# A change to a kernel

A Trainium2 kernel in Tile. Each change is traced through the code before it is run; then its result is given, and at the end why.

## The inputs

From the reference program:

~~~python
D_MODEL = 1024
BATCH = 1
SEQ = 4096
DEPTH = 1
D_HYENA = 768
D_LRU = 768
D_MIX = D_HYENA + D_LRU
N_HYENA_GROUPS = 12
N_LRU_HEADS = 12
LRU_HEAD_DIM = D_LRU // N_LRU_HEADS
D_IN = 4 * D_HYENA + 2 * D_LRU
HYENA_SHORT_CONV = 3
LRU_CONV = 4
FILTER_EMB_DIM = 33
FILTER_BANDS = (FILTER_EMB_DIM - 1) // 2
FILTER_HIDDEN = 64
FILTER_TARGET = 1e-2
FAST_DECAY_PCT = 0.3
SLOW_DECAY_PCT = 1.5
MIN_DECAY = math.log(FILTER_TARGET) / FAST_DECAY_PCT
MAX_DECAY = math.log(FILTER_TARGET) / SLOW_DECAY_PCT
LRU_C = 8.0
EPS = 1e-6
kernel_name = "hymba_hyena_rglru_bidir_block"
_drawn_inputs = setup_inputs
def setup_inputs(seed: int = 0) -> dict:
    key = jax.random.key(seed)
    ks = iter(jax.random.split(key, 40))
    f32 = jnp.float32
    def nrm(shape, scale):
        return jax.random.normal(next(ks), shape, f32) * scale
    x = jax.random.normal(next(ks), (BATCH, SEQ, D_MODEL), f32)
    a_c = jax.random.uniform(next(ks), (DEPTH, 2, D_LRU), f32, 0.9, 0.999)
    a_base = a_c ** (1.0 / LRU_C)
    lru_lam = jnp.log(a_base) - jnp.log1p(-a_base)
    return {
        "x": x,
        "norm_g": 1.0 + nrm((DEPTH, D_MODEL), 0.02),
        "w_in": nrm((DEPTH, D_MODEL, D_IN), D_MODEL ** -0.5),
        "hy_conv_w": nrm((DEPTH, HYENA_SHORT_CONV, 3 * D_HYENA), HYENA_SHORT_CONV ** -0.5),
        "hy_conv_b": nrm((DEPTH, 3 * D_HYENA), 0.02),
        "flt_w1": nrm((DEPTH, FILTER_EMB_DIM, FILTER_HIDDEN), FILTER_EMB_DIM ** -0.5),
        "flt_b1": nrm((DEPTH, FILTER_HIDDEN), 0.02),
        "flt_f1": 1.0 + nrm((DEPTH, FILTER_HIDDEN), 0.02),
        "flt_w2": nrm((DEPTH, FILTER_HIDDEN, FILTER_HIDDEN), FILTER_HIDDEN ** -0.5),
        "flt_b2": nrm((DEPTH, FILTER_HIDDEN), 0.02),
        "flt_f2": 1.0 + nrm((DEPTH, FILTER_HIDDEN), 0.02),
        "flt_w3": nrm((DEPTH, FILTER_HIDDEN, FILTER_HIDDEN), FILTER_HIDDEN ** -0.5),
        "flt_b3": nrm((DEPTH, FILTER_HIDDEN), 0.02),
        "flt_f3": 1.0 + nrm((DEPTH, FILTER_HIDDEN), 0.02),
        "flt_w4": nrm((DEPTH, FILTER_HIDDEN, 2 * D_HYENA), FILTER_HIDDEN ** -0.5),
        "hy_skip": nrm((DEPTH, D_HYENA), 0.5),
        "lru_conv_w": nrm((DEPTH, LRU_CONV, D_LRU), LRU_CONV ** -0.5),
        "lru_conv_b": nrm((DEPTH, D_LRU), 0.02),
        "lru_wa": nrm((DEPTH, 2, N_LRU_HEADS, LRU_HEAD_DIM, LRU_HEAD_DIM), LRU_HEAD_DIM ** -0.5),
        "lru_ba": nrm((DEPTH, 2, D_LRU), 0.02),
        "lru_wx": nrm((DEPTH, 2, N_LRU_HEADS, LRU_HEAD_DIM, LRU_HEAD_DIM), LRU_HEAD_DIM ** -0.5),
        "lru_bx": nrm((DEPTH, 2, D_LRU), 0.02),
        "lru_lam": lru_lam,
        "hy_out_g": 1.0 + nrm((DEPTH, D_HYENA), 0.02),
        "lru_out_g": 1.0 + nrm((DEPTH, D_LRU), 0.02),
        "w_out": nrm((DEPTH, D_MIX, D_MODEL), D_MIX ** -0.5),
        "final_g": 1.0 + nrm((D_MODEL,), 0.02),
    }
def setup_inputs(seed=0):
    import zlib
    import numpy as np
    out = dict(_drawn_inputs(seed))
    spreads = {}
    factors = {'norm_g': 3.19,
     'hy_conv_b': 4.44,
     'flt_b1': 8.0,
     'flt_f1': 8.0,
     'flt_b2': 8.0,
     'flt_f2': 8.0,
     'flt_b3': 8.0,
     'flt_f3': 64.0,
     'lru_ba': 25.488,
     'lru_bx': 23.331,
     'hy_out_g': 35.928,
     'lru_out_g': 33.237,
     'final_g': 7.85}
    for name, (base, spread) in spreads.items():
        noise = np.random.default_rng([zlib.crc32(name.encode()), seed]).standard_normal(out[name].shape)
        drawn = base * np.exp(spread * noise) if base else spread * noise
        out[name] = __import__('jax').numpy.asarray(drawn.astype(out[name].dtype))
    for name, factor in factors.items():
        out[name] = (out[name] * factor).astype(out[name].dtype)
    return out
~~~

## The kernel

This version passes the check below. Parts that the changes do not touch are left out, as marked.

~~~python
import itertools
import math
from contextlib import ExitStack
import numpy as np
import concourse.bass as bass
import concourse.tile as tile
from concourse import mybir
from concourse.masks import make_identity
from concourse._compat import with_exitstack
F32 = mybir.dt.float32
F32R = mybir.dt.float32r
AF = mybir.ActivationFunctionType
ALU = mybir.AluOpType
PSUM = bass.MemoryType.PSUM
DRAM = bass.MemoryType.DRAM
P = 128
L = 4096
D = 1024
C = 768
CB = C // P
KT = D // P
TC = 512
KH = 2
NR = 3
NE = 3
NO = 8
LEAD = 3
NCH = L // TC
NX = 9
S1 = 1.0
S2 = 1.0
X1 = 10
X2 = 16
S3 = 1.6
WU = 0.5
WM = 0.27
WI = 2.2
AHEAD = 3
EPS = 1e-6
TWO_PI = 2.0 * math.pi
# ... lines 41 to 43 left out
MAGIC = 1.5 * 2.0 ** 23
PI_LO = 3.1415925
def shape_constants():
# ... lines 47 to 49 left out
    bands = np.linspace(1e-4, 15, 16, dtype=f)
    ang = (w[:, None] * bands[None, :]).astype(f).astype(np.float64)
    z = np.concatenate([t[:, None], np.cos(ang), -np.sin(ang)], 1).astype(f)
    zf = np.zeros((P, L), f)
    zf[:33] = z.T
    zf[64:97, 1:] = z[:0:-1].T
    tn = np.zeros((P, 64), f)
    tn[:64] = -t.reshape(64, 64)
    trev = np.ones(L, f)
    trev[1:] = t[:0:-1]
    tn[64:] = -trev.reshape(64, 64)
    lo, hi = math.log(1e-2) / 0.3, math.log(1e-2) / 1.5
    absd = np.abs(np.linspace(lo, hi, C, dtype=f))[None, :]
    pp = np.arange(128)[:, None].astype(np.float64)
    k1 = np.arange(64)[None, :].astype(np.float64)
    fa = np.zeros((128, 128))
# ... lines 66 to 69 left out
    tb = np.zeros((128, 65, 128))
    ib = np.zeros((128, 65, 128))
    for k in range(65):
        th = TWO_PI * ((j[:, None] * (k + 128 * j[None, :])) % 8192) / 8192
        c, s = np.cos(th), np.sin(th)
        if k == 0 or k == 64:
            r = 0 if k == 0 else 64
            tb[r:r + 64, k, :64] = c
            tb[r:r + 64, k, 64:] = -s
        else:
            tb[:64, k, :64] = c
            tb[:64, k, 64:] = -s
            tb[64:, k, :64] = s
            tb[64:, k, 64:] = c
        wre = np.concatenate([c.T, s.T], 1)
        wim = np.concatenate([-s.T, c.T], 1)
# ... lines 86 to 88 left out
        if k == 64:
            wre = np.concatenate([np.zeros((64, 64)), c.T], 1)
            wim = np.concatenate([np.zeros((64, 64)), -s.T], 1)
        ib[:64, k], ib[64:, k] = wre, wim
    p64 = np.arange(64)[None, :].astype(np.float64)
    kk = np.arange(64)[:, None].astype(np.float64)
    fi = np.zeros((128, 64))
    fi[:64] = 2 * np.cos(TWO_PI * kk * p64 / 128) / 8192
    fi[0] = 1.0 / 8192
    fi[64:] = -2 * np.sin(TWO_PI * kk * p64 / 128) / 8192
    fi[64] = np.cos(math.pi * p64[0]) / 8192
    return dict(c_zf=zf, c_tn=tn, c_absd=absd.astype(f), c_fa=fa.astype(f), c_tb=tb.astype(f),
                c_ib=ib.astype(f), c_fi=fi.astype(f))
@with_exitstack
def tile_hymba_block(ctx: ExitStack, tc: tile.TileContext, a: dict, out: bass.AP, dbg=None):
    nc = tc.nc
    dram = ctx.enter_context(tc.tile_pool(name="dram", bufs=1, space=DRAM))
    cst = ctx.enter_context(tc.tile_pool(name="cst", bufs=1))
    xs = [[dram.tile([P, KH, TC], F32, name=f"xs{n}_{h}") for h in range(KT // KH)] for n in range(NCH)]
    xb_d = [dram.tile([P, L], F32, name=f"xbd{b}") for b in range(CB)]
    ut_d = dram.tile([L, C], F32, name="utd")
    x0_d = [dram.tile([P, L], F32, name=f"x0d{b}") for b in range(CB)]
    yt_d = dram.tile([L, C], F32, name="ytd")
    yl_d = [dram.tile([P, L], F32, name=f"yld{b}") for b in range(CB)]
    yf_d = [dram.tile([P, L], F32, name=f"yfd{b}") for b in range(CB)]
    s_d = [dram.tile([2, CB, P, TC], F32, name=f"sd{n}") for n in range(NCH)]
    ef_d = dram.tile([2, 64, 64, C], F32, name="efd")
    eu_d = dram.tile([2, 64, 64, C], F32, name="eud")
    ey_d = dram.tile([2, 64, 64, C], F32, name="eyd")
    ident = cst.tile([P, P], F32, name="ident")
    make_identity(nc, ident)
    identr = cst.tile([P, P], F32R, name="identr")
    nc.vector.tensor_copy(identr, ident)
    def flip(dst, src):
        nc.tensor.transpose(dst.bitcast(F32R), src, identr)
    ones = cst.tile([P, 1], F32, name="ones")
    nc.vector.memset(ones, 1.0)
    epsb = cst.tile([P, 1], F32, name="epsb")
    nc.vector.memset(epsb, EPS)
    rn = cst.tile([P, CB], F32, name="rn")
    main = ctx.enter_context(tc.tile_pool(name="main", bufs=1))
    psm = ctx.enter_context(tc.tile_pool(name="psm", bufs=1, space=PSUM))
    psctx = ExitStack()
    pcfg = dict(pool=psctx.enter_context(tc.tile_pool(name="psa", bufs=1, space=PSUM)), aux=2, hi=0)
    right = ExitStack()
    xpool = right.enter_context(tc.tile_pool(name="xpool", bufs=1, side="right"))
    NW = 8
    def mm_ps():
        return psm.tile([P, TC], F32, name="mm", bufs=2)
    def aux_ps():
        return pcfg["pool"].tile([P, 2, 512], F32, name="aux", bufs=pcfg["aux"])
# ... lines 140 to 149 left out
    def load_params(gi, eng):
        rows = xpool.tile([P, KT, P], F32, name="s4", bufs=2)[:, 0, :]
        nc.vector.memset(rows, 0.0)
        cols = cst.tile([P, P], F32, name=f"cols{gi}")
        r0 = 0
        for name, src, n in groups[gi]:
# ... lines 156 to 160 left out
        ps = aux_ps()[:, 0, 0:P]
        nc.tensor.transpose(ps, rows, ident)
        nc.vector.tensor_copy(cols, ps)
    def prm(name, i):
        t, c0 = par[name]
        return t[:, c0 + i:c0 + i + 1]
    half_b = cst.tile([P, 24], F32, name="half_b")
    sp4 = cst.tile([P, 12], F32, name="sp4")
    nsp4 = cst.tile([P, 12], F32, name="nsp4")
    fb = cst.tile([P, 3], F32, name="fb")
    def derived_params():
# ... lines 172 to 174 left out
        t = lambda n: cst.tile([P, 12], F32, name="sp_" + n)
# ... lines 176 to 195 left out
    x0w = cst.tile([P, 24], F32, name="x0w")
    def scale_x0_conv():
        hcw, c0 = par["hcw"]
        for k in range(3):
            nc.vector.tensor_tensor(x0w[:, 6 * k:6 * k + 6], hcw[:, c0 + 18 * k + 6:c0 + 18 * k + 12], rn, ALU.mult)
        hcb, c0 = par["hcb"]
        nc.vector.tensor_tensor(x0w[:, 18:24], hcb[:, c0 + 6:c0 + 12], rn, ALU.mult)
    halo = cst.tile([P, 24, 3], F32, name="halo")
    nc.gpsimd.memset(halo, 0.0)
    def split_x(raw):
        x = xpool.tile([P, 2, TC], F32R, name="x", bufs=NX)
        if pcfg["hi"] == 0:
            nc.gpsimd.tensor_copy(x[:, 0], raw)
        else:
            nc.scalar.activation(x[:, 0], raw, AF.Copy)
        nc.vector.tensor_tensor(x[:, 1], raw, x[:, 0].bitcast(F32), ALU.subtract)
        return x
    def phase_x():
        tiles = []
        with tc.tile_pool(name="xp", bufs=1, side="right") as xp:
            for n in range(NCH):
                xt = [xp.tile([P, D], F32, name="xt", bufs=4) for _ in range(4)]
                ss = xp.tile([P, 2, 4], F32, name="ss", bufs=2)
                for q in range(4):
                    t0 = n * TC + q * P
                    nc.sync.dma_start(xt[q], a["x"][0, t0:t0 + P, :])
                    for h in range(2):
                        sq = pcfg["pool"].tile([P, TC], F32, name="xt", bufs=1)
                        nc.scalar.activation(sq, xt[q][:, h * TC:(h + 1) * TC], AF.Square, accum_out=ss[:, h, q:q + 1])
                rt = xp.tile([P, 4], F32, name="rt", bufs=2)
# ... lines 226 to 228 left out
                for q in range(4):
                    nc.vector.tensor_scalar(xt[q], xt[q], rt[:, q:q + 1], None, op0=ALU.mult)
                chunk = []
                for kt in range(KT):
                    ps = pcfg["pool"].tile([P, TC], F32, name="xt", bufs=1)
                    for q in range(4):
                        nc.tensor.transpose(ps[:, q * P:(q + 1) * P], xt[q][:, kt * P:(kt + 1) * P], ident)
                    g = prm("ng", kt)
                    if kt % KH == 0:
                        raw = xpool.tile([P, KH, TC], F32, name="xraw", bufs=NR)
                    nc.scalar.activation(raw[:, kt % KH], ps, AF.Copy, scale=g)
                    chunk.append(split_x(raw[:, kt % KH]))
                    if kt % KH == KH - 1:
                        nc.sync.dma_start(xs[n][kt // KH], raw)
                yield chunk
    def load_x(n):
        chunk = []
        for h in range(KT // KH):
            raw = xpool.tile([P, KH, TC], F32, name="xraw", bufs=NR)
            nc.sync.dma_start(raw, xs[n][h])
            chunk += [split_x(raw[:, i]) for i in range(KH)]
        return chunk
    def load_w(e, i):
        stg = xpool.tile([P, KT, P], F32, name="s4", bufs=2)
        nc.sync.dma_start(stg, a["w_in"][0][:, e * P:(e + 1) * P].rearrange("(k p) e -> p k e", p=P))
        if i >= NW and "wx" not in pcfg:
            pcfg["wx"] = right.enter_context(tc.tile_pool(name="wx", bufs=1, side="right"))
        w = main.tile([P, 2, KT, P], F32R, name="w", bufs=NW) if i < NW else \
            pcfg["wx"].tile([P, 2, KT, P], F32R, name="w", bufs=2)
        nc.vector.tensor_copy(w[:, 0], stg)
        nc.vector.tensor_tensor(w[:, 1], stg, w[:, 0].bitcast(F32), ALU.subtract)
        return w
    def inproj(passes, chunks):
        nxt = next(chunks)
        wt = [load_w(e, i) for i, e in enumerate(passes[0])]
        for pi, es in enumerate(passes):
            after = passes[pi + 1] if pi + 1 < len(passes) else []
            wn = []
            for n in range(NCH):
                x = nxt
                for i, (e, w) in enumerate(zip(es, wt)):
                    if i == AHEAD and n + 1 < NCH:
                        nxt = next(chunks) if pi == 0 else load_x(n + 1)
                    if i == AHEAD and n + 1 == NCH and after:
                        nxt = load_x(0)
                    ps = mm_ps()
                    for kt in range(KT):
                        nc.tensor.matmul(ps, lhsT=w[:, 0, kt, :], rhs=x[kt][:, 0], start=kt == 0, stop=False)
                        nc.tensor.matmul(ps, lhsT=w[:, 0, kt, :], rhs=x[kt][:, 1], start=False, stop=False)
                        nc.tensor.matmul(ps, lhsT=w[:, 1, kt, :], rhs=x[kt][:, 0], start=False, stop=kt == KT - 1)
                    consume(n, e, ps)
                    if n + 1 == NCH:
                        if i == 0:
                            next(chunks, None)
                        wn += [load_w(f, i + k) for k, f in enumerate(after[i:] if i + 1 == len(es) else after[i:i + 1])]
                    yield
            wt = wn
    def conv(n, hi, ps, w, b):
        K = len(w)
        last = n == NCH - 1
        R = xpool.tile([P, TC + 8], F32, name="raw", bufs=2)
        nc.gpsimd.tensor_copy(R[:, 0:K - 1], halo[:, hi, 0:K - 1])
        nc.scalar.activation(R[:, K - 1:K - 1 + TC], ps, AF.Copy)
        if last:
            nc.gpsimd.memset(R[:, K - 1 + TC:TC + 2 * K - 3], 0.0)
        else:
            nc.gpsimd.tensor_copy(halo[:, hi, 0:K - 1], R[:, TC:TC + K - 1])
        skip = K - 2 if n == 0 else 0
        N = TC + (K - 2 if last else 0)
        y = xpool.tile([P, TC + 8], F32, name="cv", bufs=3)
        if pcfg["hi"] == 0:
            nc.gpsimd.tensor_scalar(y[:, :N], R[:, 0:N], w[0], b, op0=ALU.mult, op1=ALU.add)
        else:
            nc.scalar.activation(y[:, :N], R[:, 0:N], AF.Identity, scale=w[0], bias=b)
        for k in range(1, K):
            nc.vector.scalar_tensor_tensor(y[:, :N], R[:, k:k + N], w[k], y[:, :N], op0=ALU.mult, op1=ALU.add)
        return y, skip, N, n * TC - (K - 2)
    def store_conv(res, dst):
        y, skip, N, t0 = res
        nc.sync.dma_start(dst[:, t0 + skip:t0 + N], y[:, skip:N])
    hold = {}
    def store_u(b, res):
        y, skip, N, t0 = res
        dst = ut_d[:, b * P:(b + 1) * P]
        ps = pcfg["pool"].tile([P, 4, P], F32, name="tp", bufs=1)
        for q in range(4):
            nc.tensor.transpose(ps[:, q, :], y[:, q * P:(q + 1) * P], ident)
        th = xpool.tile([P, 4, P], F32, name="ut", bufs=2)
        nc.scalar.activation(th, ps, AF.Copy)
        if skip:
            nc.sync.dma_start(dst[0:P - 1], th[1:, 0, :])
            nc.sync.dma_start(dst[P - 1:4 * P - 1].rearrange("(q t) c -> t q c", t=P), th[:, 1:, :])
        else:
            nc.sync.dma_start(dst[t0:t0 + TC].rearrange("(q t) c -> t q c", t=P), th)
        if N > TC:
            ps = pcfg["pool"].tile([P, 4, P], F32, name="tp", bufs=1)
            nc.tensor.transpose(ps[0:1, 0, :], y[:, TC:TC + 1], ident)
            th = xpool.tile([P, 4, P], F32, name="ut", bufs=2)
            nc.scalar.activation(th[0:1, 0], ps[0:1, 0], AF.Copy)
            nc.sync.dma_start(dst[L - 1:L], th[0:1, 0])
    def consume(n, e, ps):
        if 24 <= e < 30:
            i = e - 24
            store_conv(conv(n, 18 + i, ps, [prm("lcw", 6 * k + i) for k in range(4)], prm("lcb", i)), xb_d[i])
        elif e < 18:
            if 6 <= e < 12:
                r = conv(n, e, ps, [x0w[:, 6 * k + e - 6:6 * k + e - 5] for k in range(3)], x0w[:, 12 + e:13 + e])
            else:
                r = conv(n, e, ps, [prm("hcw", 18 * k + e) for k in range(3)], prm("hcb", e))
            if e < 6:
                hold[e] = r
            elif e < 12:
                store_conv(r, x0_d[e - 6])
            else:
                y, N = r[0], r[2]
                nc.vector.tensor_tensor(y[:, :N], y[:, :N], hold.pop(e - 12)[0][:, :N], ALU.mult)
                store_u(e - 12, r)
        else:
            g = xpool.tile([P, TC + 8], F32, name="cv", bufs=3)
            nc.scalar.activation(g[:, :TC], ps, AF.Silu)
            r, i = (0, e - 18) if e < 24 else (1, e - 30)
            nc.sync.dma_start(s_d[n][r, i], g[:, :TC])
    def phase_lru():
        T = 1024
        NT = L // T
        with tc.tile_pool(name="lru", bufs=1) as lp:
            for b in range(CB):
                wg = lp.tile([P, 4, P], F32, name="wg")
# ... lines 357 to 362 left out
                for d in range(2):
# ... lines 364 to 367 left out
                    for pair in (order[0:2], order[2:4]):
                        part = []
                        for n in pair:
                            sl = slice(n * T, (n + 1) * T)
                            xb = lp.tile([P, T], F32, name="xb", bufs=2)
                            nc.sync.dma_start(xb, xb_d[b][:, sl])
                            aa = lp.tile([P, T], F32, name="aa", bufs=3)
                            bb = lp.tile([P, T], F32, name="bb", bufs=3)
                            th = lp.tile([P, T], F32, name="th", bufs=2)
                            m2 = lp.tile([P, T], F32, name="m2", bufs=2)
                            for gi, t in enumerate((th, bb)):
                                ps = aux_ps()
                                for h in range(2):
                                    nc.tensor.matmul(ps[:, h], lhsT=wg[:, 2 * d + gi, :], rhs=xb[:, h * 512:(h + 1) * 512],
                                                     start=True, stop=True)
                                nc.scalar.activation(t, ps.rearrange("p h t -> p (h t)"), AF.Tanh, scale=0.5,
                                                     bias=half_b[:, 12 * gi + c:12 * gi + c + 1])
                            nc.scalar.activation(aa, th, AF.Exp, scale=col(nsp4), bias=col(nsp4))
                            nc.scalar.activation(th, th, AF.Tanh, scale=col(sp4), bias=col(sp4))
                            nc.vector.tensor_tensor(m2, aa, aa, ALU.mult)
                            nc.vector.scalar_tensor_tensor(m2, m2, 1.0, th, op0=ALU.add, op1=ALU.mult)
                            nc.vector.scalar_tensor_tensor(bb, bb, 1.0, xb, op0=ALU.add, op1=ALU.mult)
                            part.append((n, sl, aa, bb, m2))
                            yield
                        for _, _, _, _, m2 in part:
                            nc.scalar.activation(m2, m2, AF.Sqrt, scale=0.25)
                        for n, sl, aa, bb, m2 in part:
# ... lines 395 to 398 left out
                            if d == 0:
                                ini = 0.0 if prev is None else prev[:, T - 1:T]
                                nc.vector.tensor_tensor_scan(bb, aa, bb, ini, op0=ALU.mult, op1=ALU.add)
                                nc.sync.dma_start(yf_d[b][:, sl], bb)
                            else:
                                hf = lp.tile([P, T], F32, name="hf", bufs=1)
                                nc.sync.dma_start(hf, yf_d[b][:, sl])
                                ini = 0.0 if prev is None else prev[:, 0:1]
                                nc.vector.tensor_tensor_scan(bb[:, ::-1], aa[:, ::-1], bb[:, ::-1], ini,
                                                             op0=ALU.mult, op1=ALU.add)
                                nc.gpsimd.tensor_tensor(hf, hf, bb, ALU.add)
                                nc.sync.dma_start(yl_d[b][:, sl], hf)
                            prev = bb
                        yield
    def split(dst, src):
        nc.scalar.activation(dst[:, 0], src, AF.Copy)
        nc.vector.tensor_tensor(dst[:, 1], src, dst[:, 0].bitcast(F32), ALU.subtract)
    def mm3(ps, lhs, rhs):
        for h in range(2):
            for i, (x, y) in enumerate(((0, 0), (0, 1), (1, 0))):
                nc.tensor.matmul(ps[:, h, :NH], lhsT=lhs[:, x], rhs=rhs[:, y, h * NH:(h + 1) * NH], start=i == 0, stop=i == 2)
    NH = 384
    def hv(t):
        return t[:, :, 0:NH]
    def cv2(t):
        return t.rearrange("p (h c) -> p h c", h=2)
    def phase_filter():
        with ExitStack() as st:
            hid = []
            for i in range(2):
                t = st.enter_context(tc.tile_pool(name=f"hid{i}", bufs=1)).tile([P, 2048], F32, name=f"hid{i}")
                nc.sync.dma_start(t, a["c_zf"][:, i * 2048:(i + 1) * 2048])
                hid.append(t)
            yield
            with tc.tile_pool(name="flm", bufs=1) as fm:
                T = 1024
                for li, (nm, kk_) in enumerate((("w1", 33), ("w2", 64), ("w3", 64))):
                    wb = fm.tile([P, P], F32, name="b" + nm)
                    nc.vector.memset(wb, 0.0)
                    nc.sync.dma_start(wb[0:kk_, 0:64], a["flt_" + nm][0])
                    nc.sync.dma_start(wb[64:64 + kk_, 64:], a["flt_" + nm][0])
                    for n in range(L // T):
                        hc = hid[n // 2][:, n % 2 * T:(n % 2 + 1) * T]
                        ps = aux_ps()
                        for q in range(2):
                            nc.tensor.matmul(ps[:, q], lhsT=wb, rhs=hc[:, q * 512:(q + 1) * 512], start=True, stop=True)
                        ar = fm.tile([P, T], F32, name="ar", bufs=2)
                        nc.scalar.activation(ar, ps.rearrange("p h t -> p (h t)"), AF.Identity, scale=prm(f"f{li + 1}", 0),
                                             bias=fb[:, li:li + 1])
                        kk = fm.tile([P, T], F32, name="kk", bufs=2)
# ... lines 449 to 456 left out
            fw = st.enter_context(tc.tile_pool(name="flt", bufs=1))
            w4 = fw.tile([P, 2, C], F32R, name="w4")
            w4f = fw.tile([P, C], F32, name="win", bufs=2)
# ... lines 460 to 462 left out
            absd = fw.tile([P, C], F32, name="absd")
            nc.sync.dma_start(absd, a["c_absd"].partition_broadcast(P)[:, 0, :])
            tn = fw.tile([P, 64], F32, name="tn")
            nc.sync.dma_start(tn, a["c_tn"])
            faf = fw.tile([P, C], F32, name="win", bufs=2)[:, 0:P]
            nc.sync.dma_start(faf, a["c_fa"])
            fa = fw.tile([P, 2, P], F32R, name="fa")
            split(fa, faf)
            lhs = []
            for i in range(2):
                t = fw.tile([P, 2, 64], F32, name=f"lh{i}")
                nc.gpsimd.memset(t, 0.0)
                lhs.append(t)
            acc = fw.tile([P, C], F32, name="acc")
# ... lines 477 to 479 left out
            for j in list(range(1, 64)) + [0]:
# ... lines 481 to 485 left out
                lr = fw.tile([P, 2, P], F32R, name="lr", bufs=2)
# ... lines 487 to 489 left out
                win = fw.tile([P, C], F32, name="win", bufs=2)
# ... lines 491 to 493 left out
                kw = fw.tile([P, C], F32, name="kw", bufs=3)
# ... lines 495 to 497 left out
                if j == 0:
# ... lines 499 to 503 left out
                    skr = fw.tile([P, C], F32, name="win", bufs=2)[0:1]
# ... lines 505 to 510 left out
                kr = fw.tile([P, 2, C], F32R, name="kr", bufs=1)
# ... lines 512 to 517 left out
    def phase_u():
        JB = 2
        with tc.tile_pool(name="uu", bufs=1) as up:
            f0 = up.tile([P, P], F32, name="f0")
            nc.sync.dma_start(f0[0:64], a["c_fa"][0:64])
            nc.sync.dma_start(f0[64:], a["c_fa"][0:64])
            fu = up.tile([P, 2, P], F32R, name="fu")
            nc.vector.tensor_copy(fu[:, 0], f0)
            nc.vector.tensor_tensor(fu[:, 1], f0, fu[:, 0].bitcast(F32), ALU.subtract)
            ev = eu_d.rearrange("r k j c -> (r k) j c")
            uv = ut_d.rearrange("(p j) c -> p j c", j=64)
            for g in range(64 // JB):
                ui = up.tile([64, JB, C], F32, name="uin", bufs=3)
                nc.sync.dma_start(ui, uv[:, g * JB:(g + 1) * JB, :])
                t = up.tile([P, JB, C], F32R, name="ut", bufs=2)
                nc.vector.tensor_copy(t[0:64], ui)
                nc.vector.tensor_tensor(t[64:], ui, t[0:64].bitcast(F32), ALU.subtract)
                stg = up.tile([P, JB, C], F32, name="ustg", bufs=3)
                for j in range(JB):
                    ps = aux_ps()
                    for h in range(2):
                        for w in range(2):
                            nc.tensor.matmul(ps[:, h, :NH], lhsT=fu[:, w], rhs=t[:, j, h * NH:(h + 1) * NH],
                                             start=w == 0, stop=w == 1)
                    nc.scalar.activation(cv2(stg[:, j]), hv(ps), AF.Copy)
                nc.sync.dma_start(ev[:, g * JB:(g + 1) * JB, :], stg)
                yield WU
    sgn = cst.tile([P, 1], F32, name="sgn")
    nc.vector.memset(sgn[0:64], -1.0)
    nc.vector.memset(sgn[64:], 1.0)
    def phase_mid():
        with tc.tile_pool(name="mid", bufs=1) as mp:
            def load(src, s, name):
                t = mp.tile([P, C], F32, name=name, bufs=3)
                nc.sync.dma_start(t, src[:, s].rearrange("r j c -> r j c"))
                return t
            def tabs(k):
                r = []
                for nm in ("c_tb", "c_ib"):
                    t = mp.tile([P, P], F32, name=nm, bufs=3)
                    nc.sync.dma_start(t, a[nm][:, k, :])
                    r.append(t)
                return r
            def dft(w, t):
                ps = aux_ps()
                for h in range(2):
                    nc.tensor.matmul(ps[:, h, :NH], lhsT=w, rhs=t[:, h * NH:(h + 1) * NH], start=True, stop=True)
                return hv(ps)
            def spectrum(ef, eu, tb):
                ph = dft(tb, ef)
                ha = mp.tile([P, C], F32, name="ha", bufs=2)
                hb = mp.tile([P, C], F32, name="hb", bufs=2)
                nc.scalar.activation(cv2(ha)[0:64], ph[0:64], AF.Copy)
                nc.vector.tensor_copy(cv2(ha)[64:], ph[0:64])
                nc.scalar.activation(cv2(hb)[64:], ph[64:], AF.Copy)
                nc.scalar.activation(cv2(hb)[0:64], ph[64:], AF.Copy)
                pu = dft(tb, eu)
                us = mp.tile([P, C], F32, name="us", bufs=2)
                nc.scalar.activation(cv2(us)[0:64], pu[64:], AF.Copy)
                nc.vector.tensor_copy(cv2(us)[64:], pu[0:64])
                r = mp.tile([P, C], F32, name="r", bufs=2)
                nc.vector.tensor_tensor(cv2(r), pu, cv2(ha), ALU.mult)
                nc.gpsimd.tensor_tensor(us, us, hb, ALU.mult)
                nc.vector.scalar_tensor_tensor(r, us, sgn, r, op0=ALU.mult, op1=ALU.add)
                return r
            def inverse(terms, s):
                ps = aux_ps()
                for h in range(2):
                    for m, (w, t) in enumerate(terms):
                        nc.tensor.matmul(ps[:, h, :NH], lhsT=w, rhs=t[:, h * NH:(h + 1) * NH], start=m == 0,
                                         stop=m == len(terms) - 1)
                o = mp.tile([P, C], F32, name="o", bufs=2)
                nc.scalar.activation(cv2(o), hv(ps), AF.Copy)
                nc.sync.dma_start(ey_d[:, s].rearrange("r j c -> r j c"), o)
            pend = None
            for k in range(64):
                ef, eu = load(ef_d, k, "ef"), load(eu_d, k, "eu")
                terms = []
                for kk in ((0, 64) if k == 0 else (k,)):
                    tb, ib = tabs(kk)
                    terms.append((ib, spectrum(ef, eu, tb)))
                    yield WM
                if pend is not None:
                    inverse(*pend)
                yield WM
                pend = (terms, k)
            inverse(*pend)
    def phase_iy():
        with tc.tile_pool(name="iy", bufs=1) as ip:
            fz = ip.tile([P, 2, P], F32, name="fz")
            nc.vector.memset(fz, 0.0)
            for i in range(2):
                nc.sync.dma_start(fz[:, i, 64 * i:64 * i + 64], a["c_fi"])
            fi = ip.tile([P, 2, 2, P], F32R, name="fi")
            nc.vector.tensor_copy(fi[:, 0], fz)
            nc.vector.tensor_tensor(fi[:, 1], fz, fi[:, 0].bitcast(F32), ALU.subtract)
            ev = ey_d.rearrange("r k j c -> (r k) j c")
            yv = yt_d.rearrange("(p j) c -> j p c", j=64)
            for g in range(32):
                e = ip.tile([P, 2, C], F32, name="e", bufs=NE)
                nc.sync.dma_start(e, ev[:, 2 * g:2 * g + 2, :])
                es = ip.tile([P, 2, 2, C], F32R, name="es", bufs=2)
                nc.scalar.activation(es[:, 0], e, AF.Copy)
                nc.vector.tensor_tensor(es[:, 1], e, es[:, 0].bitcast(F32), ALU.subtract)
                ps = aux_ps()
                for h in range(2):
                    m = 0
                    for i in range(2):
                        for fp, ep in ((0, 0), (0, 1), (1, 0)):
                            nc.tensor.matmul(ps[:, h, :NH], lhsT=fi[:, fp, i], rhs=es[:, ep, i, h * NH:(h + 1) * NH],
                                             start=m == 0, stop=m == 5)
                            m += 1
                o = ip.tile([P, C], F32, name="yo", bufs=3)
                nc.scalar.activation(cv2(o), hv(ps), AF.Copy)
                for i in range(2):
                    nc.sync.dma_start(yv[2 * g + i], o[64 * i:64 * i + 64])
                yield WI
    def phase_out():
        T = 256
        NM = L // T
        with tc.tile_pool(name="oa", bufs=1) as oa, tc.tile_pool(name="ob", bufs=1, side="right") as ob:
            os_ = {}
            wos = {}
            gfin = []
            def load_wo(i):
                stg = oa.tile([P, D], F32, name="ostg", bufs=1)
                nc.sync.dma_start(stg, a["w_out"][0, i * P:(i + 1) * P, :])
                g = prm("hog", i) if i < CB else prm("log", i - CB)
                w = (main.tile([P, 2, KT, P], F32R, name="w", bufs=NW) if len(wos) < NW
                     else ob.tile([P, 2, KT, P], F32R, name=f"w{i}")).rearrange("p h k e -> p h (k e)")
                nc.scalar.activation(w[:, 0], stg, AF.Copy, scale=g)
                nc.vector.scalar_tensor_tensor(w[:, 1], stg, g, w[:, 0].bitcast(F32), op0=ALU.mult, op1=ALU.subtract)
                wos[i] = w
            def prepare(m, r):
                sl = slice(m * T, (m + 1) * T)
                if m not in os_:
                    os_[m] = []
                    for q in range(2):
                        o = ob.tile([P, D], F32, name="o", bufs=NO)
                        nc.sync.dma_start(o, a["x"][0, m * T + q * P:m * T + (q + 1) * P, :])
                        os_[m].append(o)
                S = oa.tile([P, CB, T], F32, name="S", bufs=2)
                t0 = m * T % TC
                nc.sync.dma_start(S, s_d[m * T // TC][r].rearrange("i p t -> p i t")[:, :, t0:t0 + T])
                y = oa.tile([P, CB, T], F32, name="y", bufs=2)
                for b in range(CB):
                    nc.sync.dma_start(y[:, b, :], (x0_d, yl_d)[r][b][:, sl])
                if r == 0:
                    for q in range(2):
                        yt = ob.tile([P, C], F32R, name="yt", bufs=3)
                        nc.sync.dma_start(yt.bitcast(F32), yt_d[m * T + q * P:m * T + (q + 1) * P, :])
                        for h in range(2):
                            ps = mm_ps()[:, :NH].rearrange("p (b t) -> p b t", t=P)
                            for b in range(3):
                                flip(ps[:, b], yt[:, (3 * h + b) * P:(3 * h + b + 1) * P])
                            v = y[:, 3 * h:3 * h + 3, q * P:(q + 1) * P]
                            nc.vector.tensor_tensor(v, ps, v, ALU.mult)
                nc.vector.tensor_tensor(S, S, y, ALU.mult)
                nc.scalar.activation(y, y, AF.Square)
                A = oa.tile([P, 2, CB, T], F32R, name="A", bufs=2)
                nc.scalar.activation(A[:, 0], S, AF.Copy)
                nc.vector.tensor_tensor(A[:, 1], S, A[:, 0].bitcast(F32), ALU.subtract)
                sy = ob.tile([P, T], F32, name="sy", bufs=2)
                nc.vector.tensor_reduce(sy, y.rearrange("p b t -> p t b"), axis=mybir.AxisListType.X, op=ALU.add)
                pss = mm_ps()[:, 0:2]
                for q in range(2):
                    nc.tensor.matmul(pss[:, q:q + 1], lhsT=sy[:, q * P:(q + 1) * P], rhs=ones, start=True, stop=True)
                rr = ob.tile([P, 2], F32, name="rr", bufs=4)
                nc.scalar.activation(rr, pss, AF.Sqrt, scale=1.0 / C, bias=epsb)
                nc.vector.reciprocal(rr, rr)
                return A, rr
            def project(m, r, A, rr):
                for q in range(2):
                    ps = aux_ps()
                    for h in range(2):
                        sl = slice(h * 512, (h + 1) * 512)
                        for b in range(CB):
                            w = wos[r * CB + b]
                            ht, lt = A[:, 0, b, q * P:(q + 1) * P], A[:, 1, b, q * P:(q + 1) * P]
                            nc.tensor.matmul(ps[:, h], lhsT=ht, rhs=w[:, 0, sl], start=b == 0, stop=False)
                            nc.tensor.matmul(ps[:, h], lhsT=ht, rhs=w[:, 1, sl], start=False, stop=False)
                            nc.tensor.matmul(ps[:, h], lhsT=lt, rhs=w[:, 0, sl], start=False, stop=b == CB - 1)
# ... lines 700 to 702 left out
            def finish(m):
                for q, o in enumerate(os_.pop(m)):
                    sq = ob.tile([P, D], F32, name="osq", bufs=2)
                    fs = ob.tile([P, 1], F32, name="fs", bufs=4)
                    nc.scalar.activation(sq, o, AF.Square, accum_out=fs)
                    nc.scalar.activation(fs, fs, AF.Sqrt, scale=1.0 / D, bias=epsb)
                    nc.vector.reciprocal(fs, fs)
                    nc.vector.scalar_tensor_tensor(sq, o, fs, gfin[0], op0=ALU.mult, op1=ALU.mult)
                    nc.sync.dma_start(out[0, m * T + q * P:m * T + (q + 1) * P, :], sq)
# ... lines 712 to 717 left out
            for i, t in enumerate(tasks):
                nxt = prepare(*tasks[i + 1]) if i + 1 < len(tasks) else None
                if i == 0:
                    for j in range(CB):
                        load_wo(j)
                    gfin.append(ob.tile([P, D], F32, name="gfin"))
# ... lines 724 to 729 left out
    def weave(*streams):
        st = [[g, n, 0.0] for g, n in streams]
        while st:
            x = min(st, key=lambda v: v[2] / v[1])
            try:
                w = next(x[0])
                x[2] += 1.0 if w is None else w
            except StopIteration:
                st.remove(x)
    proj = inproj([[24, 25, 26, 27, 28, 29] + uvp(0), uvp(1) + uvp(2) + uvp(3) + uvp(4) + uvp(5),
                   list(range(6, 12)) + [18, 19, 20], [21, 22, 23] + list(range(30, 36))], phase_x())
    flt = phase_filter()
    load_params(0, nc.gpsimd)
    for _ in range(4):
        next(proj)
# ... lines 745 to 747 left out
    weave((itertools.islice(proj, 20), 20), (itertools.islice(flt, 12), 12))
    weave((itertools.islice(proj, 40 + X1), 40 + X1), (flt, 32 * 1.6 * S1))
    scale_x0_conv()
    weave((itertools.islice(proj, 80 + X2 - X1), 80 + X2 - X1), (phase_lru(), 72 * S2))
    psctx.close()
    pcfg.update(pool=psctx.enter_context(tc.tile_pool(name="psb", bufs=1, space=PSUM)), aux=3, hi=1)
    weave((proj, 144 - X2), (itertools.chain(phase_u(), phase_mid(), phase_iy()), (32 * WU + 129 * WM + 32 * WI) * S3))
    right.close()
    phase_out()
    psctx.close()
    if dbg:
        for name, dst in dbg.items():
            src = dict(x0=x0_d, xb=xb_d, yl=yl_d)[name]
            for b in range(CB):
                nc.sync.dma_start(dst[b * P:(b + 1) * P], src[b])
_INS = ['x', 'norm_g', 'w_in', 'hy_conv_w', 'hy_conv_b', 'flt_w1', 'flt_b1', 'flt_f1', 'flt_w2', 'flt_b2', 'flt_f2',
        'flt_w3', 'flt_b3', 'flt_f3', 'flt_w4', 'hy_skip', 'lru_conv_w', 'lru_conv_b', 'lru_wa', 'lru_ba', 'lru_wx',
        'lru_bx', 'lru_lam', 'hy_out_g', 'lru_out_g', 'w_out', 'final_g']
def kernel(**inputs):
# ... lines 767 to 772 left out
    for name, v in given.items():
        arrays[f"in_{name}_dram"] = v
        args[name] = nc.dram_tensor(f"in_{name}_dram", v.shape, mybir.dt.from_np(v.dtype), kind="ExternalInput").ap()
    out = nc.dram_tensor("out_0_dram", (1, L, D), F32, kind="ExternalOutput").ap()
    with tile.TileContext(nc, schedule_with_timeline_sim=True) as tc:
        tile_hymba_block(tc, args, out)
    r = _run(nc, [arrays], core_ids=[0])
    return r.results[0]["out_0_dram"]
~~~

## The check

Each version is built for the chip and then run in the instruction-level simulator with its race detector on. The run must end, and the outputs must be finite and agree with the reference within bounds. A version can fail by a data race, a semaphore race, a deadlock, NaN or inf, wrong values, a read of memory that it has not written, or a refusal by the build. The simulator fills memory that was never written with NaN and refuses most reads of bytes that still belong to an earlier tile. Tile gives a tile its slot at its first write; tiles of one tag take their slots in the order in which the code first writes them, while other ready work may be reordered; a deadlock over slots is found when the kernel is built.

## Change 1, to the kernel above

~~~diff
--- before.py
+++ after.py
@@ -29,7 +29,7 @@
 NX = 9
 S1 = 1.0
 S2 = 1.0
-X1 = 10
+X1 = 14
 X2 = 16
 S3 = 1.6
 WU = 0.5
@@ -97,8 +97,7 @@
     fi[0] = 1.0 / 8192
     fi[64:] = -2 * np.sin(TWO_PI * kk * p64 / 128) / 8192
     fi[64] = np.cos(math.pi * p64[0]) / 8192
-    return dict(c_zf=zf, c_tn=tn, c_absd=absd.astype(f), c_fa=fa.astype(f), c_tb=tb.astype(f),
-                c_ib=ib.astype(f), c_fi=fi.astype(f))
+    return dict(c_zf=zf, c_tn=tn, c_absd=absd.astype(f), c_fa=fa.astype(f), c_tabs=np.stack([tb, ib], 2).astype(f), c_fi=fi.astype(f))
 @with_exitstack
 def tile_hymba_block(ctx: ExitStack, tc: tile.TileContext, a: dict, out: bass.AP, dbg=None):
     nc = tc.nc
@@ -117,10 +116,6 @@
     ey_d = dram.tile([2, 64, 64, C], F32, name="eyd")
     ident = cst.tile([P, P], F32, name="ident")
     make_identity(nc, ident)
-    identr = cst.tile([P, P], F32R, name="identr")
-    nc.vector.tensor_copy(identr, ident)
-    def flip(dst, src):
-        nc.tensor.transpose(dst.bitcast(F32R), src, identr)
     ones = cst.tile([P, 1], F32, name="ones")
     nc.vector.memset(ones, 1.0)
     epsb = cst.tile([P, 1], F32, name="epsb")
@@ -248,13 +243,15 @@
             nc.sync.dma_start(raw, xs[n][h])
             chunk += [split_x(raw[:, i]) for i in range(KH)]
         return chunk
+    wx = {}
     def load_w(e, i):
         stg = xpool.tile([P, KT, P], F32, name="s4", bufs=2)
         nc.sync.dma_start(stg, a["w_in"][0][:, e * P:(e + 1) * P].rearrange("(k p) e -> p k e", p=P))
-        if i >= NW and "wx" not in pcfg:
-            pcfg["wx"] = right.enter_context(tc.tile_pool(name="wx", bufs=1, side="right"))
+        if i >= NW and i not in wx:
+            wx[i] = ExitStack()
+            pcfg[i] = wx[i].enter_context(tc.tile_pool(name=f"wx{i}", bufs=1, side="right"))
         w = main.tile([P, 2, KT, P], F32R, name="w", bufs=NW) if i < NW else \
-            pcfg["wx"].tile([P, 2, KT, P], F32R, name="w", bufs=2)
+            pcfg[i].tile([P, 2, KT, P], F32R, name="w", bufs=1)
         nc.vector.tensor_copy(w[:, 0], stg)
         nc.vector.tensor_tensor(w[:, 1], stg, w[:, 0].bitcast(F32), ALU.subtract)
         return w
@@ -282,6 +279,8 @@
                             next(chunks, None)
                         wn += [load_w(f, i + k) for k, f in enumerate(after[i:] if i + 1 == len(es) else after[i:i + 1])]
                     yield
+            for i in [i for i in wx if i >= NW + 1]:
+                wx.pop(i).close()
             wt = wn
     def conv(n, hi, ps, w, b):
         K = len(w)
@@ -313,7 +312,7 @@
         ps = pcfg["pool"].tile([P, 4, P], F32, name="tp", bufs=1)
         for q in range(4):
             nc.tensor.transpose(ps[:, q, :], y[:, q * P:(q + 1) * P], ident)
-        th = xpool.tile([P, 4, P], F32, name="ut", bufs=2)
+        th = xpool.tile([P, KT, P], F32, name="s4", bufs=2)[:, 0:4]
         nc.scalar.activation(th, ps, AF.Copy)
         if skip:
             nc.sync.dma_start(dst[0:P - 1], th[1:, 0, :])
@@ -323,7 +322,7 @@
         if N > TC:
             ps = pcfg["pool"].tile([P, 4, P], F32, name="tp", bufs=1)
             nc.tensor.transpose(ps[0:1, 0, :], y[:, TC:TC + 1], ident)
-            th = xpool.tile([P, 4, P], F32, name="ut", bufs=2)
+            th = xpool.tile([P, KT, P], F32, name="s4", bufs=2)[:, 0:4]
             nc.scalar.activation(th[0:1, 0], ps[0:1, 0], AF.Copy)
             nc.sync.dma_start(dst[L - 1:L], th[0:1, 0])
     def consume(n, e, ps):
@@ -401,7 +400,7 @@
                                 nc.vector.tensor_tensor_scan(bb, aa, bb, ini, op0=ALU.mult, op1=ALU.add)
                                 nc.sync.dma_start(yf_d[b][:, sl], bb)
                             else:
-                                hf = lp.tile([P, T], F32, name="hf", bufs=1)
+                                hf = lp.tile([P, T], F32, name="hf", bufs=2)
                                 nc.sync.dma_start(hf, yf_d[b][:, sl])
                                 ini = 0.0 if prev is None else prev[:, 0:1]
                                 nc.vector.tensor_tensor_scan(bb[:, ::-1], aa[:, ::-1], bb[:, ::-1], ini,
@@ -413,10 +412,11 @@
     def split(dst, src):
         nc.scalar.activation(dst[:, 0], src, AF.Copy)
         nc.vector.tensor_tensor(dst[:, 1], src, dst[:, 0].bitcast(F32), ALU.subtract)
-    def mm3(ps, lhs, rhs):
+    def mm3(ps, lhs, rhs, first=True, last=True):
         for h in range(2):
             for i, (x, y) in enumerate(((0, 0), (0, 1), (1, 0))):
-                nc.tensor.matmul(ps[:, h, :NH], lhsT=lhs[:, x], rhs=rhs[:, y, h * NH:(h + 1) * NH], start=i == 0, stop=i == 2)
+                nc.tensor.matmul(ps[:, h, :NH], lhsT=lhs[:, x], rhs=rhs[:, y, h * NH:(h + 1) * NH],
+                                 start=first and i == 0, stop=last and i == 2)
     NH = 384
     def hv(t):
         return t[:, :, 0:NH]
@@ -547,21 +547,23 @@
     nc.vector.memset(sgn[64:], 1.0)
     def phase_mid():
         with tc.tile_pool(name="mid", bufs=1) as mp:
-            def load(src, s, name):
-                t = mp.tile([P, C], F32, name=name, bufs=3)
-                nc.sync.dma_start(t, src[:, s].rearrange("r j c -> r j c"))
+            def load(src, s, name, eng):
+                t = mp.tile([P, 2, C], F32R, name=name, bufs=2)
+                raw = t[:, 1].bitcast(F32)
+                nc.sync.dma_start(raw, src[:, s].rearrange("r j c -> r j c"))
+                nc.scalar.activation(t[:, 0], raw, AF.Copy)
+                eng.tensor_tensor(t[:, 1], raw, t[:, 0].bitcast(F32), ALU.subtract)
                 return t
             def tabs(k):
-                r = []
-                for nm in ("c_tb", "c_ib"):
-                    t = mp.tile([P, P], F32, name=nm, bufs=3)
-                    nc.sync.dma_start(t, a[nm][:, k, :])
-                    r.append(t)
-                return r
+                t = mp.tile([P, 2, 2, P], F32R, name="tabs", bufs=2)
+                raw = mp.tile([P, C], F32, name="r", bufs=3)[:, 0:2 * P].rearrange("p (w e) -> p w e", e=P)
+                nc.sync.dma_start(raw, a["c_tabs"][:, k])
+                nc.gpsimd.tensor_copy(t[:, 0], raw)
+                nc.gpsimd.tensor_tensor(t[:, 1], raw, t[:, 0].bitcast(F32), ALU.subtract)
+                return t[:, :, 0], t[:, :, 1]
             def dft(w, t):
                 ps = aux_ps()
-                for h in range(2):
-                    nc.tensor.matmul(ps[:, h, :NH], lhsT=w, rhs=t[:, h * NH:(h + 1) * NH], start=True, stop=True)
+                mm3(ps, w, t)
                 return hv(ps)
             def spectrum(ef, eu, tb):
                 ph = dft(tb, ef)
@@ -575,23 +577,23 @@
                 us = mp.tile([P, C], F32, name="us", bufs=2)
                 nc.scalar.activation(cv2(us)[0:64], pu[64:], AF.Copy)
                 nc.vector.tensor_copy(cv2(us)[64:], pu[0:64])
-                r = mp.tile([P, C], F32, name="r", bufs=2)
+                r = mp.tile([P, C], F32, name="r", bufs=3)
                 nc.vector.tensor_tensor(cv2(r), pu, cv2(ha), ALU.mult)
                 nc.gpsimd.tensor_tensor(us, us, hb, ALU.mult)
                 nc.vector.scalar_tensor_tensor(r, us, sgn, r, op0=ALU.mult, op1=ALU.add)
-                return r
+                rs = mp.tile([P, 2, C], F32R, name="rs", bufs=2)
+                split(rs, r)
+                return rs
             def inverse(terms, s):
                 ps = aux_ps()
-                for h in range(2):
-                    for m, (w, t) in enumerate(terms):
-                        nc.tensor.matmul(ps[:, h, :NH], lhsT=w, rhs=t[:, h * NH:(h + 1) * NH], start=m == 0,
-                                         stop=m == len(terms) - 1)
-                o = mp.tile([P, C], F32, name="o", bufs=2)
+                for m, (w, t) in enumerate(terms):
+                    mm3(ps, w, t, m == 0, m == len(terms) - 1)
+                o = mp.tile([P, C], F32, name="r", bufs=3)
                 nc.scalar.activation(cv2(o), hv(ps), AF.Copy)
                 nc.sync.dma_start(ey_d[:, s].rearrange("r j c -> r j c"), o)
             pend = None
             for k in range(64):
-                ef, eu = load(ef_d, k, "ef"), load(eu_d, k, "eu")
+                ef, eu = load(ef_d, k, "ef", nc.vector), load(eu_d, k, "eu", nc.gpsimd)
                 terms = []
                 for kk in ((0, 64) if k == 0 else (k,)):
                     tb, ib = tabs(kk)
@@ -636,6 +638,8 @@
         T = 256
         NM = L // T
         with tc.tile_pool(name="oa", bufs=1) as oa, tc.tile_pool(name="ob", bufs=1, side="right") as ob:
+            identr = ob.tile([P, P], F32R, name="identr")
+            nc.vector.tensor_copy(identr, ident)
             os_ = {}
             wos = {}
             gfin = []
@@ -669,7 +673,7 @@
                         for h in range(2):
                             ps = mm_ps()[:, :NH].rearrange("p (b t) -> p b t", t=P)
                             for b in range(3):
-                                flip(ps[:, b], yt[:, (3 * h + b) * P:(3 * h + b + 1) * P])
+                                nc.tensor.transpose(ps[:, b].bitcast(F32R), yt[:, (3 * h + b) * P:(3 * h + b + 1) * P], identr)
                             v = y[:, 3 * h:3 * h + 3, q * P:(q + 1) * P]
                             nc.vector.tensor_tensor(v, ps, v, ALU.mult)
                 nc.vector.tensor_tensor(S, S, y, ALU.mult)
@@ -752,6 +756,7 @@
     psctx.close()
     pcfg.update(pool=psctx.enter_context(tc.tile_pool(name="psb", bufs=1, space=PSUM)), aux=3, hi=1)
     weave((proj, 144 - X2), (itertools.chain(phase_u(), phase_mid(), phase_iy()), (32 * WU + 129 * WM + 32 * WI) * S3))
+    wx.pop(NW).close()
     right.close()
     phase_out()
     psctx.close()
~~~

### Trace

1. The diff, hunk by hunk.
- `X1` 10 to 14: the second `weave` takes 54 `proj` steps, the third 82.
- `c_tb`, `c_ib` stacked into `c_tabs`, shape [128, 65, 2, 128].
- `identr` and `flip` leave `cst`.
- `load_w`: one pool `wx{i}` per index i ≥ 8, tag "w", bufs=1.
- `inproj`: after each pass, pools with i ≥ 9 close.
- `store_u` (two hunks): `th` moves to tag "s4", bufs=2, view `[:, 0:4]`.
- `hf` bufs 1 to 2.
- `mm3` gains `first`, `last`.
- `load`: [P, 2, C] F32R, bufs=2, split in place. `tabs`: one tile "tabs", bufs=2, staged through tag "r". `dft` calls `mm3`.
- `spectrum`: "r" bufs=3, returns new tile "rs", bufs=2. `inverse`: `mm3` per term into `aux_ps()`, `o` on tag "r".
- `phase_out`: `identr` in `ob`, transpose written inline.
- `wx.pop(NW).close()` before `right.close()`.

2. Step counts. 4 + 20 + 54 + 82 = 160, as before (4 + 20 + 50 + 86); lines 745 to 747 are left out. `uvp` is not printed; with two entries per call, the passes hold 8, 10, 9, 9 blocks, or 64 + 80 + 72 + 72 = 288 steps. The last weave's 144 − 16 = 128 gives 160 + 128 = 288, which agrees.

3. The `wx` pools. In pass 0, chunk 7, i = 7 loads `after[7:]` with indices 7, 8, 9, so `wx8` and `wx9` open. The new loop follows at once: `for i in [i for i in wx if i >= NW + 1]: wx.pop(i).close()`. It runs at the end of pass 0, with `wx` = {8, 9}, and closes `wx9` before `wt = wn`. Pass 1 then reads `wt[9]`, a tile of the closed pool, in every chunk. Is that refused, or are its bytes handed on? `wx9` is on the right side; the right-side pools opened later are only `ob`, after `right.close()`. How the builder treats a tile used after its pool closes is not printed, and the Trainium skill does not say. This stays an open risk, not a finding.

4. `wx8` with one slot. At the end of pass 1, i = 8 runs its matmuls with the old `wt[8]`, then loads index 8 for pass 2. The old tile's last readers precede the new write in the code, so the slot frees. Pass 2 ends the same way, at i = 8. Index 9 is not loaded again, since passes 2 and 3 hold 9 blocks. `wx.pop(NW)` finds key 8.

5. `th` on "s4". The slot is [P, 8, 128] fp32; the view is [P, 4, 128], matching `ps`. Each `th` is written by the activation and read by its own DMAs; each `stg` is written by DMA and read by two vector instructions. No "s4" tile is held across another allocation, so two slots rotate freely. `hf` with two slots only loosens a wait.

6. `load`. The DMA writes `raw = t[:, 1].bitcast(F32)` from an fp32 source, so no cast is asked of the sync queue. `t[:, 0]` is written from `raw`, then `t[:, 1]` is rewritten element for element. All operands are SBUF, legal for GpSimd. `ef`, `eu` of trip k are read only by the `spectrum` calls of trip k, so bufs=2 suffices.

7. `tabs` layout. `c_tabs[:, k]` is [128, 2, 128], equal to `raw`. `t[:, :, 0]` is [P, hi/lo, 128] of `tb`, so `lhs[:, x]` in `mm3` picks hi or lo correctly.

8. Slots of "tabs", run by hand. Each tile holds both `tb`, read by `dft`, and `ib`, read by `inverse`.
- k = 0, kk = 0: tile T0 takes slot 1. `terms` keeps its `ib`.
- k = 0, kk = 64: tile T1 takes slot 2. `terms` keeps its `ib`.
- `pend` is None, so no `inverse` is traced; `pend = (terms, 0)`.
- k = 1: `tabs(1)` allocates T2, first written by `nc.gpsimd.tensor_copy(t[:, 0], raw)`. Both slots are held until `inverse(terms of 0)` has read T0 or T1. That call is traced after `spectrum` of k = 1: `if pend is not None: inverse(*pend)`.
The old code had `bufs=3` for `c_ib`, exactly these three live tiles.

9. Slots of "rs". RS0 and RS1 come from k = 0 and are read only by `inverse(…, 0)`. RS2 of k = 1 is a third tile on two slots. The old `r` had this same shape, bufs=2 with three tiles, and passed. The reason is in the tags: RS2's write only has to wait for `inverse(0)`, which is other ready work. So "rs" alone forms no cycle.

10. Can `inverse(0)` run ahead of T2's write? It needs a PSUM tile of tag "aux" (`aux=3` in `psb`). The code order of first writes on "aux" is: A0, A1 (kk = 0), A2, A3 (kk = 64), A4 = `dft(tb, ef)` of k = 1, A5 = `dft(tb, eu)` of k = 1, A6 = `inverse(0)`. Tiles of one tag are first written in code order, so A6's first matmul follows A4's and A5's. A4's first matmul has `lhsT=lhs[:, 0]` from T2. The chain: T2 write needs a "tabs" slot; the slot needs the matmuls of `inverse(0)`; those write A6; A6 follows A4; A4 needs T2. This is a closed cycle on every schedule. In the old code A4 and A5 needed only `c_tb`, freed after its `dft`, and `c_ib` had three slots, so nothing closed. The `proj` steps woven in use "mm" and offer no way out.

11. Later trips. From k = 2 on, the live "tabs" tiles are T(k−1), awaiting `inverse`, and T(k): two slots would do, through k = 63. Only the double term of k = 0 overflows.

12. Tag "r". Order: raw, r, raw, r, raw, r, o. Each `raw` is released by two GpSimd instructions, each `r` by `split`. The r of k = 1 waits on RS2, while o takes another of the three slots; no further cycle arises here.

13. `inverse` accumulation. `ps[:, 0]` and `ps[:, 1]` are 512 fp32 each, one bank each. The Trainium skill, "PSUM — Partial Sum Buffer", states that a first matmul clears the bits of only the bank holding its output. Term 0 starts each bank once, term 1 adds with `first` false, so the interleaving is sound.

14. `identr` is written by `tensor_copy` at the top of `phase_out`, ahead of every `prepare`; the inline transpose has the operands of `flip`. SBUF totals cannot be formed from the printed lines.

15. Weighing. The cycle of step 10 is certain and is a slot deadlock, found at build. The early close of `wx9` in step 3 could bring a refusal earlier in tracing, but that rests on unprinted builder behaviour, as does space. The forecast is a deadlock on "tabs" at k = 1 of `phase_mid`.

Verdict before the run: it deadlocks (chance of passing: 4 in 100).

### Result

The version deadlocked.

~~~text
DeadlockException: Deadlock detected!
Tile ef_12224 (needed by I-12225, InstDMACopy from kernel.py::553) is waiting for a slot of tag 'ef' (without tag= or offset=, a tile's tag is its name) of pool 'mid' (bufs=2); all of that tag's slots are held by ef_12112, ef_12171.
Tile eu_12228 (needed by I-12229, InstDMACopy from kernel.py::553) is waiting for a slot of tag 'eu' (without tag= or offset=, a tile's tag is its name) of pool 'mid' (bufs=2); all of that tag's slots are held by eu_12116, eu_12175.
Tile tabs_12120 (needed by I-12123, InstTensorCopy from kernel.py::561) is waiting for a slot of tag 'tabs' (without tag= or offset=, a tile's tag is its name) of pool 'mid' (bufs=2); all of that tag's slots are held by tabs_12008, tabs_12043.
If the tiles on a line above must be live at the same time, raise bufs= for their tag or give some of them another tag.
  line 782, in kernel: with tile.TileContext(nc, schedule_with_timeline_sim=True) as tc:
~~~

## Trying a fix

Step 10 found the cycle: tabs_12120, the tile of k = 1, waits while tabs_12008 and tabs_12043 of k = 0 hold both slots; ef_12224 and eu_12228 only queue behind it. `inverse` must precede `spectrum` of k = 1. Step 3's early `wx9` close is mended too.

~~~diff
--- before.py
+++ after.py
@@ -280,5 +280,5 @@
                         wn += [load_w(f, i + k) for k, f in enumerate(after[i:] if i + 1 == len(es) else after[i:i + 1])]
                     yield
-            for i in [i for i in wx if i >= NW + 1]:
+            for i in [i for i in wx if i >= max(NW + 1, len(after))]:
                 wx.pop(i).close()
             wt = wn
@@ -603,5 +603,8 @@
                     inverse(*pend)
                 yield WM
-                pend = (terms, k)
+                if k == 0:
+                    inverse(terms, k)
+                else:
+                    pend = (terms, k)
             inverse(*pend)
     def phase_iy():
~~~

With `inverse` of k = 0 traced first, its "aux" tile precedes those of k = 1, so both "tabs" and both "rs" tiles free; later trips keep two live. No slot is added. `wx9` now lasts through pass 1, costing 8 KiB there; with "ut" gone and `hf` doubled, that does not exceed the original total. Left-out lines and the already larger "mid" pool remain the risk. Chance of passing: 88 in 100.

The patched version passed the check.

The pass confirms that the slot cycle is gone. It was in the simulator; nothing was run on a chip. The patch cures the fault; for that cycle it gives up only the deferral of the k = 0 `inverse` past the `spectrum` of k = 1. "`inverse` must precede" is too strong: a third "tabs" slot, untried, would also break this cycle if it fits. For `wx9`, "mended" is unproven: no printed run tested that hunk alone, and it gives up the early release.

## Why change 1 failed

The check states the deciding rule: tiles of one tag are first written in code order, so a deferred `inverse` cannot take its "aux" tile before the `dft` calls traced ahead of it. Before the change, `c_ib` had `bufs=3`, and `c_tb` was a tile of its own, freed after its `dft` calls. At k = 1 those `dft` calls therefore needed no slot that only `inverse` of k = 0 could free. The change put both tables into one "tabs" tile on two slots, and both slots were held for that `inverse`.

On a chip. The build stops while the instructions are being ordered, so no program exists and nothing reaches a chip.

The trace in hindsight. Step 10 decided it, on step 8's count of three live tiles for two slots. Step 2 guessed two entries per `uvp` call, which is not printed; the total of 288 agrees. Step 3's doubt is settled only in part: the failing version was traced to the exit of the `TileContext` with the early close of `wx9` in it and was not refused before the deadlock. The patched version removes that close, so its pass does not test it. Step 14's space doubt is settled for the patched version, which passed. Step 9's claim that "rs" alone forms no cycle was not run: the patched version also cuts "rs" to two live tiles.

To carry over. When two tables with different last readers are merged into one tile, or `bufs` shrinks in a loop whose consumer is deferred by a trip, count the live tiles at every trip, an irregular first one included. Then check whether the deferred consumer, on any tag that it writes, must follow a first write that itself needs the missing slot.
